# A change to a kernel

A Trainium2 kernel in raw Bass. Each change is traced through the code before it is run; then its result is given, and at the end why.

## The inputs

From the reference program:

~~~python
D_MODEL = 1024
BATCH = 1
SEQ = 512
DEPTH = 1
D_MIX = D_MODEL
D_HG = D_MIX // 2
HG_HEAD_DIM = 128
HG_HEADS = D_HG // HG_HEAD_DIM
D_RG = D_MIX - D_HG
RG_BLOCKS = 8
RG_BLOCK_DIM = D_RG // RG_BLOCKS
RG_CONV_W = 4
RG_CONV_LEFT = RG_CONV_W // 2
RG_C = 8.0
D_FF = 2816
CHUNK = 64
EPS = 1e-6
N_MOD = 9
IN_COLS = 5 * D_HG + 2 * D_RG
kernel_name = "hymba_hgrn2_rglru_macaron_adaln"
~~~

The reference program's inputs, by name, type and shape:

~~~text
x: float32 [1, 512, 1024]
c: float32 [1, 1024]
w_ada: float32 [1, 1024, 9216]
b_ada: float32 [1, 9216]
ffn1_norm: float32 [1, 1024]
ffn1_w1: float32 [1, 1024, 2816]
ffn1_w3: float32 [1, 1024, 2816]
ffn1_w2: float32 [1, 2816, 1024]
mix_norm: float32 [1, 1024]
w_in: float32 [1, 1024, 3584]
hg_lb_fwd: float32 [2, 512]
hg_lb_bwd: float32 [2, 512]
hg_out_norm: float32 [1, 128]
rg_conv_w: float32 [1, 4, 512]
rg_conv_b: float32 [1, 512]
rg_wa_fwd: float32 [1, 8, 64, 64]
rg_ba_fwd: float32 [1, 512]
rg_wx_fwd: float32 [1, 8, 64, 64]
rg_bx_fwd: float32 [1, 512]
rg_lam_fwd: float32 [1, 512]
rg_wa_bwd: float32 [1, 8, 64, 64]
rg_ba_bwd: float32 [1, 512]
rg_wx_bwd: float32 [1, 8, 64, 64]
rg_bx_bwd: float32 [1, 512]
rg_lam_bwd: float32 [1, 512]
w_out: float32 [1, 1024, 1024]
ffn2_norm: float32 [1, 1024]
ffn2_w1: float32 [1, 1024, 2816]
ffn2_w3: float32 [1, 1024, 2816]
ffn2_w2: float32 [1, 2816, 1024]
final_norm: float32 [1024]
~~~

## The kernel

This version passes the check below. Parts that the changes do not touch are left out, as marked.

~~~python
from contextlib import ExitStack
import numpy as np
import concourse.bass as bass
from concourse import mybir
F32 = mybir.dt.float32
F32R = mybir.dt.float32r
U8 = mybir.dt.uint8
ALU = mybir.AluOpType
ACT = mybir.ActivationFunctionType
P = 128
T = 512
D = 1024
FF = 2816
KD = D // P
KF = FF // P
TC = T // P
HEADS = 4
RT = 4
N_MOD = 9
EPS = 1e-6
UNIT = KD * P
# ... lines 22 to 29 left out
N_UNITS = U_FFN2 + 3 * KF
# ... lines 31 to 33 left out
           + [(w, 3) for w in "qfb"] + [("gate", 2), ("gate", 3)])
EVACS = [sum(w != "v" for w, _ in Z_UNITS[:m + 1]) for m in range(len(Z_UNITS))]
TANH_MIN = -1.0 + 2.0 ** -24
OUT_BLOCKS = ([(k, o) for k in range(6) for o in range(4)] + [(k, o) for k in range(5) for o in (4, 5)]
# ... lines 38 to 43 stand in the diff
_at = 0
for _name, _n in (("c", 8), ("b_ada", 72), ("norm0", 8), ("norm1", 8), ("norm2", 8), ("norm3", 8),
                  ("lb", 16), ("hg_norm", 1), ("conv_w", 16), ("conv_b", 4), ("ba", 8), ("bx", 8), ("lam", 8)):
    VEC[_name] = _at
    _at += _n
N_VEC = _at
def build(nc, xt, wu, wada, vecs_in, bd_in, consts_in, out):
    with ExitStack() as ctx:
        place = [nc.sbuf_base + (-nc.sbuf_base) % 64]
        def at(name, shape, dt, offset):
            n = int(np.prod(shape[1:])) * (1 if dt == U8 else 4)
            return nc.alloc_sbuf_tensor_at(name, shape, dt, offset=offset), offset + (n + 63) // 64 * 64
# ... lines 56 to 58 left out
        def sem(name):
            return ctx.enter_context(nc.semaphore(name))
        x = sb("x", [P, KD, T])
        h_at = place[0]
        hhi = sb("hhi", [P, KD, T], F32R)
        hlo = sb("hlo", [P, KD, T], F32R)
        raw = sb("raw", [P, 2, UNIT])
        whi = sb("whi", [P, 2, UNIT], F32R)
        wlo = sb("wlo", [P, 2, UNIT], F32R)
        vecs = sb("vecs", [P, N_VEC])
        ident = sb("ident", [P, P])
        ones = sb("ones", [P, P])
        epst = sb("epst", [P, 1])
        cs = sb("cs", [P, KD])
        mods = sb("mods", [P, N_MOD * KD])
        scale = sb("scale", [P, 3 * KD])
# ... lines 75 to 78 left out
        tmp = sb("tmp", [P, 2, T])
        small = sb("small", [P, 136])
        sp4, nsp4 = small[:, 0:8], small[:, 8:16]
        lbm, omh = small[:, 16:24], small[:, 24:32]
        nomh, omk = small[:, 120:128], small[:, 128:136]
# ... lines 84 to 94 stand in the diff
        outt, _ = at("outt", [P, KD, T], F32, arena)
        yhi, _ = at("yhi", [P, KD, T], F32R, h_at)
        ylo, _ = at("ylo", [P, KD, T], F32R, h_at + KD * T * 4)
        off = arena
        vn, off = at("vn", [P, TC, T], F32, off)
        pt, off = at("pt", [P, TC * TC, P], F32, off)
        w3, off = at("w3", [P, 2, 3, T], F32, off)
        cum, off = at("cum", [P, 2, 2, T], F32, off)
        dif, off = at("dif", [P, 2, 2, T], F32, off)
        dec, off = at("dec", [P, 2, 2, T], F32, off)
        qk, off = at("qk", [P, 2, 2, T], F32, off)
        lg, off = at("lg", [P, 2 * 517], F32, off)
        far, off = at("far", [P, 4, P], F32, off)
        tot, off = at("tot", [P, 2, TC], F32, off)
        etot, off = at("etot", [P, 2, 2, TC], F32, off)
        lgend, off = at("lgend", [P, TC], F32, off)
        masks, off = at("masks", [P, 7, P], U8, off)
        resets, off = at("resets", [P, T], F32, off)
        osb, osq = tmp[:, 0, :], tmp[:, 1, :]
        sg, off = at("sg", [P, HEADS, T], F32, off)
        xc, off = at("xc", [P, RT, T], F32, off)
        rxp, off = at("rxp", [P, RT, T + 4], F32, off)
        hr, _ = at("hr", [P, RT, T], F32, off - RT * (T + 4) * 4)
        gg, _ = at("gg", [P, RT, T], F32, off)
        ra, off = at("ra", [P, RT, T], F32, off)
        on, _ = at("on", [P, HEADS, T], F32, off)
        rt, off = at("rt", [P, RT, T], F32, off)
        ri, off = at("ri", [P, RT, T], F32, off)
        mask_f = dif[:].rearrange("p a l t -> p (a l t)")[:, 0:7 * P]
        a2 = tmp
        bd, off = at("bd", [P, 4, RT, P], F32, off)
# ... lines 126 to 137 stand in the diff
        ones_set, cs_done, small_done = sem("ones_set"), sem("cs_done"), sem("small_done")
        ada_added, mod_summed, mod_ready = sem("ada_added"), sem("mod_summed"), sem("mod_ready")
        cols_ready = sem("cols_ready")
        sq_done, sq_added, sq_used = sem("sq_done"), sem("sq_added"), sem("sq_used")
        rms_done, rinv_done = sem("rms_done"), sem("rinv_done")
        diag_done, rb_done, htmp_done = sem("diag_done"), sem("rb_done"), sem("htmp_done")
        hhi_done, hlo_done = sem("hhi_done"), sem("hlo_done")
        zq_done, gelu_done = sem("zq_done"), sem("gelu_done")
        silu_done, gate_prod, ghi_done, glo_done = sem("silu_done"), sem("gate_prod"), sem("ghi_done"), sem("glo_done")
        x_ready, out_ready, stored = sem("x_ready"), sem("out_ready"), sem("stored")
# ... lines 148 to 161 left out
        def vec(name, i=0, n=1):
            return vecs[:, VEC[name] + i:VEC[name] + i + n]
        def mod(name, i=0, n=1):
            m = MODS.index(name) * KD + i
            return mods[:, m:m + n]
        SHIFT = ("sh1", "sh2", "sh3")
        STEPS = 4 + len(LEVELS)
# ... lines 169 to 179 left out
            g = STEPS * h + s - n
            return (g // STEPS, g % STEPS) if g >= 0 else None
        block = ctx.enter_context(nc.Block())
        @block.sync
# ... lines 184 to 201 stand in the diff
                                  ).then_inc(raw_loaded[s], 16)
            for d in range(KD):
                sp_.wait_ge(out_ready, d + 1)
                sp_.dma_start(out[d * P:(d + 1) * P, :], outt[:, d, :]).then_inc(stored, 16)
            sp_.wait_ge(stored, 16 * KD)
        @block.gpsimd
        def _(pool):
            def add_squares(n, part):
                if part == 0:
                    pool.wait_ge(sq_done, KD * n + 4)
                    nc.gpsimd.tensor_tensor(sq[:, 0:2, :], sq[:, 0:2, :], sq[:, 2:4, :], ALU.add).then_inc(sq_added, 1)
                    pool.wait_ge(sq_added, 4 * n + 1)
                    nc.gpsimd.tensor_tensor(sq[:, 0, :], sq[:, 0, :], sq[:, 1, :], ALU.add).then_inc(sq_added, 1)
                else:
                    pool.wait_ge(sq_done, KD * n + 6)
                    nc.gpsimd.tensor_tensor(sq[:, 0, :], sq[:, 0, :], sq[:, 1, :], ALU.add).then_inc(sq_added, 1)
# ... lines 218 to 236 stand in the diff
            add_squares(1, 1)
            pool.wait_ge(unit_used, U_MIX)
            pool.wait_ge(sq_used, 3 * 2)
            pool.dma_start(bd[:], bd_in).then_inc(mix_loaded, 16)
            pool.dma_start(mask_f, consts_in[:, P + T:P + T + 7 * P]).then_inc(mix_loaded, 16)
            pool.dma_start(resets[:], consts_in[:, P:P + T]).then_inc(mix_loaded, 16)
# ... lines 243 to 251 left out
            for h in range(HEADS):
# ... lines 253 to 260 left out
                for i, hw in enumerate(LEVELS):
# ... lines 262 to 268 left out
                    nc.gpsimd.tensor_tensor(d5[:, :, :, 0, :], ref, c5[:, :, :, 0, :],
                                            ALU.subtract).then_inc(dif_done, 1)
# ... lines 271 to 274 left out
                    square_a(1, 3)
            for n in (2, 3):
                add_squares(n, 0)
                add_squares(n, 1)
        @block.scalar
        def _(act):
            def hi(j, slot):
                act.wait_ge(raw_loaded[slot], 16 * (j + 1))
                if not (isinstance(j, int) and j == 0):
                    act.wait_ge(unit_used, 2 * j + (slot - 1))
                nc.scalar.activation(whi[:, slot, :], raw[:, slot, :], ACT.Copy).then_inc(hi_done, 1)
            def hi_u(u):
# ... lines 287 to 319 stand in the diff
            def ffn_up(n):
                for fp in range(2):
                    up_step(n, fp, fp, 0)
                nc.scalar.preload_act_table(ACT.Silu)
                with act.Fori(1, KF // 2) as i:
                    for fp in range(2):
                        up_step(n, 2 * i + fp, fp, i)
# ... lines 327 to 332 stand in the diff
                    hi_u(u + 2)
                    if half:
                        for d in range(4):
                            square(norm, d)
                    with act.Fori(0, (PAIR_UNITS if half else HALF_UNITS - 1) // 2) as i:
# ... lines 338 to 340 left out
                for d in range(4, KD):
                    if d < 7:
                        hi_u(u + PAIR_UNITS + d - 2)
                    square(norm, d)
                root(norm)
# ... lines 346 to 362 stand in the diff
            zi = {u: m for m, u in enumerate(Z_UNITS)}
            def z_bank(m):
                act.wait_ge(unit_used, U_MIX + m + 1)
                return bank[m % 2]
# ... lines 367 to 556 left out
        def _(dve):
            def lo(j, slot):
                dve.wait_ge(hi_done, 2 * j + (slot + 1))
                nc.vector.tensor_tensor(wlo[:, slot, :], raw[:, slot, :], whi[:, slot, :],
                                        ALU.subtract).then_inc(lo_done, 1)
            def lo_u(u):
# ... lines 563 to 579 stand in the diff
                else:
# ... lines 581 to 589 stand in the diff
                dve.wait_ge(r_done, n + 1)
                nc.vector.tensor_tensor(diag[:], ident[:].unsqueeze(1).broadcast_to([P, TC, P]),
# ... lines 592 to 602 stand in the diff
                        nc.vector.scalar_tensor_tensor(tmp[:, d % 2, :], x[:, d, :], scale[:, KD * n + d:KD * n + d + 1],
                                                       rb(n), ALU.mult, ALU.mult).then_inc(htmp_done, 1)
                    if d:
                        dve.wait_ge(hhi_done, KD * n + d)
                        nc.vector.scalar_tensor_tensor(hlo[:, d - 1, :], tmp[:, (d - 1) % 2, :], mod(SHIFT[n], d - 1),
                                                       hhi[:, d - 1, :], ALU.add, ALU.subtract).then_inc(hlo_done, 1)
# ... lines 609 to 615 stand in the diff
                dve.wait_ge(silu_done, f + (KF * n + 1))
# ... lines 617 to 623 stand in the diff
                                        ALU.subtract).then_inc(glo_done, 1)
                for k in ks[2:4]:
                    ada_add(mod_j, k)
            def update(n, d, src):
                if n == 1:
                    dve.wait_ge(unit_used, U_OUT + max(OUT_BLOCKS.index((KD - 1, d)) // 8 + 1, 5 + (d > 1)))
                else:
                    dve.wait_ge(unit_used, (U_FFN1, U_FFN2)[n // 2] + 2 * KF + HALF_UNITS
                                + (0 if d < 4 else PAIR_UNITS + d - 3))
                nc.vector.scalar_tensor_tensor(x[:, d, :], src, gates[:, KD * n + d:KD * n + d + 1], x[:, d, :],
# ... lines 634 to 640 stand in the diff
                    nc.vector.scalar_tensor_tensor(scale[:, KD * (n + 1):KD * (n + 2)], mod(sc, 0, KD), 1.0,
                                                   vec(f"norm{n + 1}", 0, KD), ALU.add, ALU.mult).then_inc(cols_ready, 1)
# ... lines 643 to 649 stand in the diff
                    if n == 0 and half == 0:
                        small_values()
                    if half:
                        for d in range(4):
# ... lines 654 to 680 left out
            def small_values():
# ... lines 682 to 699 left out
                step(nc.vector.tensor_tensor(lb_e[:, 8:16], lb_e[:, 8:16], t8, ALU.mult))
                step(nc.vector.tensor_tensor(t9, lb_e[:, 0:8], lb_e[:, 8:16], ALU.add))
                step(nc.vector.tensor_tensor(t9, t9, lb_e[:, 0:8], ALU.subtract))
                step(nc.vector.tensor_scalar(omh, t9, -0.5, 0.5, ALU.mult, ALU.add))
# ... lines 704 to 732 stand in the diff
            h_split(1)
            zi = {u: m for m, u in enumerate(Z_UNITS)}
            nc.vector.memset(rxp[:, :, 0:2], 0.0).then_inc(rxp_zero, 1)
            nc.vector.memset(rxp[:, :, 2 + T:4 + T], 0.0).then_inc(rxp_zero, 1)
            conv = [0]
            def convolve(ct):
                dve.wait_ge(z_evac, ct + 1)
                dve.wait_ge(rxp_zero, 2)
                for j in range(4):
                    tap = vec("conv_w", 4 * j + ct)
                    src = rxp[:, ct, j:j + T]
                    if j == 0:
                        ins = nc.vector.tensor_scalar(xc[:, ct, :], src, tap, vec("conv_b", ct), ALU.mult, ALU.add)
                    else:
                        ins = nc.vector.scalar_tensor_tensor(xc[:, ct, :], src, tap, xc[:, ct, :], ALU.mult, ALU.add)
# ... lines 748 to 930 left out
            y_lower(6)
            rms_inverse(3, orms_done, orinv_done, odiag_done)
            o_norm(3)
# ... lines 934 to 940 stand in the diff
                update(1, d, bank[d])
            rms_inverse(2, rms_done, rinv_done, diag_done)
            lo_u(U_OUT + 9)
            h_split(2)
# ... lines 945 to 950 left out
            dve.wait_ge(rb_done, 4)
            for d in range(KD):
                nc.vector.scalar_tensor_tensor(outt[:, d, :], x[:, d, :], vec("norm3", d), rb(3), ALU.mult,
# ... lines 954 to 961 stand in the diff
            def up_step(n, f, fp, i):
                j = (U_FFN1, U_FFN2)[n] // 2 + 2 * i + fp
                if isinstance(f, int) and f == 0:
                    for t in range(KD + 2):
                        for s, k in ((0, t), (1, t - 2)):
                            if not 0 <= k < KD:
                                continue
                            if k == 0:
                                pe.wait_ge(lo_done, 2 * j + 1 + s)
                            if s == 0:
                                pe.wait_ge(hlo_done, KD * (0, 2)[n] + k + 1)
                            ins = three(bank[2 * s], s, k * P, hhi[:, k, :], hlo[:, k, :], k == 0, k == KD - 1)
                            if k == KD - 1:
                                ins.then_inc(unit_used, 1)
                    return
                for s in range(2):
                    pe.wait_ge(lo_done, 2 * j + (s + 1))
                    if not (isinstance(f, int) and f < 2) or n:
                        pe.wait_ge((silu_done, gate_prod)[s], f + (KF * n - 1))
                    for k in range(KD):
# ... lines 982 to 990 stand in the diff
                ins.then_inc(mod_summed, 1)
            def down_unit(half, slot, rhs, first, last, wait_for):
                wait_for()
                for t in range(2):
                    rhi, rlo = rhs(t)
                    for d in range(4):
                        ins = three(bank[(4, 0)[half] + d], slot, (4 * t + d) * P, rhi, rlo, first and t == 0,
                                    last and t == 1)
                ins.then_inc(unit_used, 1)
            def rhs_of(k):
                return lambda t: tuple(g[:, bass.ds(k + t, 1), :].rearrange("p a t -> p (a t)") for g in (ghi, glo))
            def ffn_down(n):
                u0 = (U_FFN1, U_FFN2)[n] + 2 * KF
                for half in range(2):
                    u = u0 + HALF_UNITS * half
                    def wait_for(u=u, half=half):
# ... lines 1007 to 1013 stand in the diff
                    with pe.Fori(0, (PAIR_UNITS - 1 if half else HALF_UNITS - 3) // 2) as i:
                        for s in range(2):
                            v = u + 1 + s
                            def wait_in(v=v, s=s, half=half):
                                pe.wait_ge(lo_done, 2 * i + (v + 1))
                                if half == 0:
                                    pe.wait_ge(glo_done, 4 * i + (KF * n + 4 + 2 * s))
                            down_unit(half, v % 2, rhs_of(4 * i + (2 + 2 * s)), False, False, wait_in)
# ... lines 1022 to 1036 left out
            def norm_sums(n, part):
                if part == 0 and n:
                    pe.wait_ge(x_ready, KD * (n - 1) + 4)
                if part < 2:
                    pe.wait_ge(sq_added, 4 * n + 2 + 2 * part)
                else:
                    pe.wait_ge(sq_done, KD * n + 8)
                slot = (0, 0, 3)[part]
                for c in range(TC):
                    ins = nc.tensor.matmul(sums(n)[:, c:c + 1], sq[:, slot, c * P:(c + 1) * P], ones[:, 0:1],
                                           start=(part == 0 and c == 0), stop=(part == 2), skip_group_check=True)
                ins.then_inc(sq_used, 1)
            def keep_busy(b, n):
                for _ in range(n):
                    nc.tensor.matmul(bank[b][:, 0:P], ident[:], ones[:], start=True, stop=True)
# ... lines 1052 to 1059 left out
            def norm_rb(n):
                pe.wait_ge(diag_done, n + 1)
                nc.tensor.matmul(rb(n), ones[:], diag[:].rearrange("p c t -> p (c t)"), start=True,
                                 stop=True).then_inc(rb_done, 1)
# ... lines 1064 to 1087 stand in the diff
            norm_turn(1, 5)
            zi = {u: m for m, u in enumerate(Z_UNITS)}
            def z_half(m, part):
                u = U_MIX + m
                what, i = Z_UNITS[m]
                if part == 0:
                    pe.wait_ge(lo_done, u + 1)
                if what == "v":
# ... lines 1096 to 1101 left out
                    for c in range(TC):
                        dst, cc = bank[2 + c], slice(c * P, (c + 1) * P)
# ... lines 1104 to 1248 left out
def layout(inputs):
# ... lines 1250 to 1254 left out
        units.append(np.stack([_col_units(w1), _col_units(w3)], axis=1).reshape(2 * KF, P, UNIT))
# ... lines 1256 to 1259 left out
    z = _col_units(w_in)
    units.append(np.stack([v[t] if what == "v" else z[Z_COLUMN[what] // P + t] for what, t in Z_UNITS]))
    w_out = i["w_out"][0]
    units.append(_block_units(np.concatenate([w_out[T:], w_out[:T]]), OUT_BLOCKS))
# ... lines 1264 to 1269 stand in the diff
            _cols(i["hg_out_norm"][0]), _cols(i["rg_conv_w"][0].reshape(-1)), _cols(i["rg_conv_b"][0])]
    for a, b in (("rg_ba_fwd", "rg_ba_bwd"), ("rg_bx_fwd", "rg_bx_bwd"), ("rg_lam_fwd", "rg_lam_bwd")):
        vecs += [_cols(i[a][0]), _cols(i[b][0])]
    bd = np.zeros((P, 4, RT, P), np.float32)
# ... lines 1274 to 1296 left out
~~~

## The check

Each version is built for the chip and then run in the instruction-level simulator with its race detector on. The run must end, and the outputs must be finite and agree with the reference within bounds. A version can fail by a data race, a semaphore race, a deadlock, NaN or inf, wrong values, a read of memory that it has not written, or a refusal by the build. The simulator fills memory that was never written with NaN and refuses most reads of bytes that still belong to an earlier tile.

## Change 1, to the kernel above

~~~diff
--- before.py
+++ after.py
@@ -38,6 +38,8 @@
               + [(k, o) for k in (6, 7) for o in range(4)] + [(k, o) for k in (5, 6, 7) for o in (4, 5)]
               + [(k, o) for o in (6, 7) for k in range(KD)])
 Z_COLUMN = {"q": 0, "f": 512, "b": 1024, "v": 1536, "g": 2048, "rx": 2560, "gate": 3072}
+BLOCKS = 4
+ON_PE = (4, 2, 2, 0)
 MODS = ("sc1", "sh1", "g1", "sh2", "sc2", "g2", "sh3", "sc3", "g3")
 MOD_AT = {"sh1": 0, "sc1": 1, "g1": 2, "sh2": 3, "sc2": 4, "g2": 5, "sh3": 6, "sc3": 7, "g3": 8}
 VEC = {}
@@ -84,11 +86,17 @@
         half_b, half_gain = small[:, 56:72], small[:, 72:73]
         arena = place[0]
         off = arena
+        early, off = at("early", [P, BLOCKS, KD, T], F32, off)
+        raw2, off = at("raw2", [P, 2, UNIT], F32, off)
+        whi2, off = at("whi2", [P, 2, UNIT], F32R, off)
+        wlo2, off = at("wlo2", [P, 2, UNIT], F32R, off)
+        off = arena
         ghi, off = at("ghi", [P, KF, T], F32R, off)
         glo, off = at("glo", [P, KF, T], F32R, off)
         sq, off = at("sq", [P, 4, T], F32, off)
         silu_sb, off = at("silu_sb", [P, T], F32, off)
         g32, off = at("g32", [P, T], F32, off)
+        sq0, _ = at("sq0", [P, KD, T], F32, off)
         ada, off = at("ada", [P, 4, D], F32, off)
         acc, off = at("acc", [P, D], F32, off)
         fin, off = at("fin", [P, D], F32, off)
@@ -126,12 +134,21 @@
         psum = ctx.enter_context(nc.psum_tensor("psum", [P, 8, T], F32))
         bank = [psum[:, b, :] for b in range(8)]
         modp = psum[:, 5, 0:8]
+        xr, rbs = sq, g32
+        def modq(q):
+            return bank[(5, 4)[q % 2]][:, 0:4]
+        def of_block(t, q):
+            return t[:, 0:2 * KD].rearrange("p (m d) -> p m d", m=2)[:, :, 2 * q:2 * q + 2]
         def sums(n):
             return bank[(6, 6, 0, 6, 7)[n]][:, 0:TC]
         def rb(n):
             return bank[(7, 7, 1, 7, 7)[n]]
-        vecs_loaded, x_loaded, mix_loaded = sem("vecs_loaded"), sem("x_loaded"), sem("mix_loaded")
-        ada_first = [sem(f"ada_first{i}") for i in range(4)]
+        vecs_loaded, mix_loaded = sem("vecs_loaded"), sem("mix_loaded")
+        x_loaded = [sem(f"x_loaded{i}") for i in range(4)]
+        first_loaded = [sem(f"first_loaded{i}") for i in range(4 * BLOCKS)]
+        first_added, block_summed, block_ready, xr_done = (sem("first_added"), sem("block_summed"), sem("block_ready"),
+                                                           sem("xr_done"))
+        rb_copied = sem("rb_copied")
         ada_loaded = [sem(f"ada_loaded{i}") for i in range(4)]
         raw_loaded = [sem(f"raw_loaded{i}") for i in range(2)]
         hi_done, lo_done, unit_used = sem("hi_done"), sem("lo_done"), sem("unit_used")
@@ -184,18 +201,19 @@
         def _(sp_):
             sp_.dma_start(vecs[:], vecs_in).then_inc(vecs_loaded, 16)
             sp_.dma_start(ident[:], consts_in[:, 0:P]).then_inc(vecs_loaded, 16)
-            for k in range(4):
-                sp_.dma_start(ada[:, k, :], wada[k]).then_inc(ada_first[k], 16)
-            for i in range(2):
-                n = KD // 2
-                sp_.dma_start(x[:, n * i:n * i + n, :], xt[T * i:T * i + T].rearrange("(d p) t -> p d t", p=P)
-                              ).then_inc(x_loaded, 16)
-            for k in range(4, 16):
-                sp_.wait_ge(ada_added, k - 3)
-                sp_.dma_start(ada[:, k % 4, :], wada[k]).then_inc(ada_first[k % 4], 16)
-            for u in range(2):
-                sp_.dma_start(raw[:, u, :], wu[u]).then_inc(raw_loaded[u], 16)
-            with sp_.Fori(1, N_UNITS // 2) as j:
+            for i in range(4):
+                n = KD // 4
+                sp_.dma_start(x[:, n * i:n * i + n, :], xt[n * P * i:n * P * i + n * P].rearrange("(d p) t -> p d t", p=P)
+                              ).then_inc(x_loaded[i], 16)
+            for q in range(BLOCKS):
+                for i in range(4):
+                    n = 4 * q + i
+                    sp_.dma_start(early[:, q, 2 * i:2 * i + 2, :].rearrange("p k c -> p (k c)"), wada[n]
+                                  ).then_inc(first_loaded[n], 16)
+                if q < 2:
+                    for u in range(2):
+                        sp_.dma_start((raw, raw2)[q][:, u, :], wu[2 * q + u]).then_inc(raw_loaded[u], 16)
+            with sp_.Fori(2, N_UNITS // 2) as j:
                 for s in range(2):
                     sp_.wait_ge(lo_done, 2 * j + (s - 1))
                     sp_.dma_start(raw[:, s, :], wu[bass.ds(2 * j + s, 1)].rearrange("a p n -> p (a n)")
@@ -218,19 +236,30 @@
                     pool.wait_ge(sq_done, KD * n + 7)
                     pool.wait_ge(sq_added, 4 * n + 3)
                     nc.gpsimd.tensor_tensor(sq[:, 0, :], sq[:, 0, :], sq[:, 2, :], ALU.add).then_inc(sq_added, 1)
-            add_squares(0, 0)
-            add_squares(0, 1)
+            def lower(u, raw, up, low):
+                pool.wait_ge(hi_done, u + 1)
+                nc.gpsimd.tensor_tensor(low[:, u % 2, :], raw[:, u % 2, :], up[:, u % 2, :], ALU.subtract
+                                        ).then_inc(lo_done, 1)
+            def x_rooted(d):
+                nc.gpsimd.tensor_tensor(xr[:, d - 4, :], x[:, d, :], rbs[:], ALU.mult).then_inc(xr_done, 1)
+            for u in range(2):
+                lower(u, raw, whi, wlo)
+            pool.wait_ge(rb_copied, 1)
+            x_rooted(4)
+            x_rooted(5)
+            for u in range(2, 4):
+                lower(u, raw2, whi2, wlo2)
+            x_rooted(6)
+            x_rooted(7)
+            pool.wait_ge(sq_added, 4)
+            pool.wait_ge(first_loaded[-1], 16)
             for k in range(8):
-                pool.wait_ge(ada_added, 13 + k)
+                if k >= 4:
+                    pool.wait_ge(ada_added, k - 3)
                 pool.dma_start(ada[:, k % 4, :], wada[16 + k]).then_inc(ada_loaded[k % 4], 16)
-                if k == 3:
-                    for u in range(2):
-                        pool.wait_ge(hi_done, u + 1)
-                        nc.gpsimd.tensor_tensor(wlo[:, u, :], raw[:, u, :], whi[:, u, :], ALU.subtract
-                                                ).then_inc(lo_done, 1)
             with pool.Fori(3, N_MOD) as j:
                 for k in range(8):
-                    pool.wait_ge(ada_added, 8 * j + (k - 3))
+                    pool.wait_ge(ada_added, 8 * j + (k - 19))
                     pool.dma_start(ada[:, k % 4, :], wada[bass.ds(8 * j + k, 1)].rearrange("a p n -> p (a n)")
                                    ).then_inc(ada_loaded[k % 4], 16)
             add_squares(1, 0)
@@ -287,33 +316,57 @@
                 if u < N_UNITS:
                     hi(u // 2, u % 2)
             def square(n, d):
-                if n == 0:
-                    act.wait_ge(x_loaded, 16 * 2)
-                else:
-                    act.wait_ge(x_ready, KD * (n - 1) + d + 1)
-                if d >= 4:
-                    act.wait_ge(sq_used, 3 * n + 1)
-                elif n:
-                    act.wait_ge(sq_used, 3 * n)
+                act.wait_ge(x_ready, KD * (n - 1) + d + 1)
+                act.wait_ge(sq_used, 3 * n + (d >= 4))
                 nc.scalar.activation(sq[:, d % 4, :], x[:, d, :], ACT.Square).then_inc(sq_done, 1)
             def root(n):
                 act.wait_ge(sq_used, 3 * (n + 1))
                 nc.scalar.activation(rms[:], sums(n), ACT.Sqrt, bias=epst[:], scale=1.0 / D).then_inc(rms_done, 1)
+            def first_square(d):
+                act.wait_ge(x_loaded[d // 2], 16)
+                nc.scalar.activation(sq0[:, d, :], x[:, d, :], ACT.Square).then_inc(sq_done, 1)
+            def hi_extra(slot):
+                act.wait_ge(raw_loaded[slot], 32)
+                nc.scalar.activation(whi2[:, slot, :], raw2[:, slot, :], ACT.Copy).then_inc(hi_done, 1)
+            def first_h(d):
+                q = d // 2
+                if d < 4:
+                    act.wait_ge(block_ready, 2 * q + 1)
+                    act.wait_ge(htmp_done, d + 1)
+                    nc.scalar.activation(hhi[:, d, :], tmp[:, d % 2, :], ACT.Identity, bias=mod("sh1", d)
+                                         ).then_inc(hhi_done, 1)
+                else:
+                    act.wait_ge(block_ready, 2 * q + 2)
+                    act.wait_ge(xr_done, d - 3)
+                    nc.scalar.activation(hhi[:, d, :], xr[:, d - 4, :], ACT.Identity, bias=mod("sh1", d),
+                                         scale=scale[:, d:d + 1]).then_inc(hhi_done, 1)
+                    act.wait_ge(hlo_done, d - 1)
+                    nc.scalar.activation(tmp[:, d % 2, :], xr[:, d - 4, :], ACT.Identity, bias=mod("sh1", d),
+                                         scale=scale[:, d:d + 1]).then_inc(htmp_done, 1)
             def h_upper(n):
-                if n == 0:
-                    act.wait_ge(mod_ready, 2)
                 for d in range(KD):
                     act.wait_ge(htmp_done, KD * n + d + 1)
                     nc.scalar.activation(hhi[:, d, :], tmp[:, d % 2, :], ACT.Identity,
                                          bias=mod(SHIFT[n], d)).then_inc(hhi_done, 1)
+            def hi_second(slot):
+                act.wait_ge(raw_loaded[slot], 48)
+                act.wait_ge(unit_used, slot + 1)
+                nc.scalar.activation(whi[:, slot, :], raw[:, slot, :], ACT.Copy).then_inc(hi_done, 1)
             def up_step(n, f, fp, i):
                 j = (U_FFN1, U_FFN2)[n] // 2 + 2 * i + fp
-                hi(j + 1, 0)
+                is_early = isinstance(f, int) and KF * n + f < 2
+                if not is_early:
+                    hi(j + 1, 0)
+                elif f:
+                    hi_second(0)
                 act.wait_ge(unit_used, 2 * j + 1)
                 if not (isinstance(f, int) and KF * n + f == 0):
                     act.wait_ge(gate_prod, f + KF * n)
                 nc.scalar.activation(silu_sb[:], bank[fp], ACT.Silu).then_inc(silu_done, 1)
-                hi(j + 1, 1)
+                if not is_early:
+                    hi(j + 1, 1)
+                elif f:
+                    hi_second(1)
                 act.wait_ge(gate_prod, f + (KF * n + 1))
                 nc.scalar.activation(ghi[:, bass.ds(f, 1), :].rearrange("p a t -> p (a t)"), g32[:],
                                      ACT.Copy).then_inc(ghi_done, 1)
@@ -327,6 +380,10 @@
             def ffn_down(n):
                 norm = (1, 3)[n]
                 u0 = (U_FFN1, U_FFN2)[n] + 2 * KF
+                if n == 0:
+                    act.wait_ge(small_done, 1)
+                    nc.scalar.activation(small[:, 32:40], small[:, 32:40], ACT.Exp).then_inc(cs_done, 1)
+                    nc.scalar.activation(small[:, 40:56], small[:, 40:56], ACT.Exp).then_inc(cs_done, 1)
                 nc.scalar.preload_act_table(ACT.Sqrt)
                 for half in range(2):
                     u = u0 + HALF_UNITS * half
@@ -346,17 +403,21 @@
                 hi_u(u + HALF_UNITS + 1)
             act.wait_ge(vecs_loaded, 32)
             nc.scalar.activation(cs[:], vec("c", 0, 8), ACT.Silu).then_inc(cs_done, 1)
-            act.wait_ge(small_done, 1)
-            nc.scalar.activation(small[:, 32:40], small[:, 32:40], ACT.Exp).then_inc(cs_done, 1)
-            nc.scalar.activation(small[:, 40:56], small[:, 40:56], ACT.Exp).then_inc(cs_done, 1)
             nc.scalar.preload_act_table(ACT.Sqrt)
             for d in range(KD):
-                square(0, d)
+                first_square(d)
             act.wait_ge(ones_set, 2)
             root(0)
             hi(0, 0)
+            first_h(0)
+            act.wait_ge(rb_done, 1)
+            nc.scalar.activation(rbs[:], rb(0), ACT.Copy).then_inc(rb_copied, 1)
             hi(0, 1)
-            h_upper(0)
+            first_h(1)
+            hi_extra(0)
+            hi_extra(1)
+            for d in range(2, KD):
+                first_h(d)
             ffn_up(0)
             ffn_down(0)
             h_upper(1)
@@ -563,17 +624,14 @@
                 if u < N_UNITS:
                     lo(u // 2, u % 2)
             def ada_add(j, k):
-                if isinstance(j, int) and j < 2:
-                    dve.wait_ge(ada_first[k % 4], 32 * j + 16 * (k // 4 + 1))
-                else:
-                    dve.wait_ge(ada_loaded[k % 4], 32 * j + (16 * (k // 4 + 1) - 64))
-                if not (isinstance(j, int) and j == 0 and k == 0):
-                    dve.wait_ge(ada_added, 8 * j + k)
+                dve.wait_ge(ada_loaded[k % 4], 32 * j + (16 * (k // 4 + 1) - 64))
+                if not (isinstance(j, int) and j == 2 and k == 0):
+                    dve.wait_ge(ada_added, 8 * j + (k - 16))
                 dst = acc
                 if k == 7:
                     dst = fin
-                    if not (isinstance(j, int) and j == 0):
-                        dve.wait_ge(mod_summed, 1 * j)
+                    if not (isinstance(j, int) and j == 2):
+                        dve.wait_ge(mod_summed, j - 2)
                 if k == 0:
                     nc.vector.tensor_scalar(dst[:], ada[:, k % 4, :], cs[:, k:k + 1], None,
                                             ALU.mult).then_inc(ada_added, 1)
@@ -581,9 +639,57 @@
                     nc.vector.scalar_tensor_tensor(dst[:], ada[:, k % 4, :], cs[:, k:k + 1], acc[:], ALU.mult,
                                                    ALU.add).then_inc(ada_added, 1)
             def mod_bias(j):
-                dve.wait_ge(mod_summed, j + 1)
+                dve.wait_ge(mod_summed, j - 1)
                 nc.vector.tensor_tensor(mods[:, bass.ds(8 * j, 8)], modp, vecs[:, bass.ds(8 * j + VEC["b_ada"], 8)],
                                         ALU.add).then_inc(mod_ready, 1)
+            def add_first_squares(i):
+                dve.wait_ge(sq_done, 4 * i + 4)
+                a = 4 * i
+                nc.vector.tensor_tensor(sq0[:, a:a + 2, :], sq0[:, a:a + 2, :], sq0[:, a + 2:a + 4, :], ALU.add
+                                        ).then_inc(sq_added, 1)
+                dve.wait_ge(sq_added, 2 * i + 1)
+                nc.vector.tensor_tensor(sq0[:, a, :], sq0[:, a, :], sq0[:, a + 1, :], ALU.add).then_inc(sq_added, 1)
+            def block_add(q, k):
+                n = sum(KD - ON_PE[i] for i in range(q)) + k - ON_PE[q]
+                half = slice(T * (q % 2), T * (q % 2) + T)
+                dve.wait_ge(first_loaded[4 * q + k // 2], 16)
+                dst = acc[:, half]
+                if k == KD - 1:
+                    dst = fin[:, half]
+                    if q >= 2:
+                        dve.wait_ge(block_summed, q - 1)
+                if k == ON_PE[q]:
+                    if q >= 2:
+                        dve.wait_ge(first_added, n)
+                    nc.vector.tensor_scalar(dst, early[:, q, k, :], cs[:, k:k + 1], None, ALU.mult).then_inc(first_added, 1)
+                else:
+                    dve.wait_ge(first_added, n)
+                    nc.vector.scalar_tensor_tensor(dst, early[:, q, k, :], cs[:, k:k + 1], acc[:, half], ALU.mult,
+                                                   ALU.add).then_inc(first_added, 1)
+            def block_columns(q):
+                dve.wait_ge(block_summed, q + 1)
+                nc.vector.tensor_tensor(of_block(mods, q), modq(q).rearrange("p (m d) -> p m d", m=2),
+                                        of_block(vecs[:, VEC["b_ada"]:VEC["b_ada"] + 2 * KD], q), ALU.add
+                                        ).then_inc(block_ready, 1)
+                dve.wait_ge(block_ready, 2 * q + 1)
+                d = 2 * q
+                nc.vector.scalar_tensor_tensor(scale[:, d:d + 2], mod("sc1", d, 2), 1.0, vec("norm0", d, 2), ALU.add,
+                                               ALU.mult).then_inc(block_ready, 1)
+            def first_tmp(d):
+                dve.wait_ge(block_ready, 2 * (d // 2) + 2)
+                if d >= 2:
+                    dve.wait_ge(hlo_done, d - 1)
+                nc.vector.scalar_tensor_tensor(tmp[:, d % 2, :], x[:, d, :], scale[:, d:d + 1], rb(0), ALU.mult,
+                                               ALU.mult).then_inc(htmp_done, 1)
+            def first_lower(d):
+                dve.wait_ge(hhi_done, d + 1)
+                if d < 4:
+                    nc.vector.scalar_tensor_tensor(hlo[:, d, :], tmp[:, d % 2, :], mod("sh1", d), hhi[:, d, :], ALU.add,
+                                                   ALU.subtract).then_inc(hlo_done, 1)
+                else:
+                    dve.wait_ge(htmp_done, d + 1)
+                    nc.vector.tensor_tensor(hlo[:, d, :], tmp[:, d % 2, :], hhi[:, d, :], ALU.subtract
+                                            ).then_inc(hlo_done, 1)
             def rms_inverse(n, done, r_done, d_done):
                 dve.wait_ge(done, n + 1)
                 nc.vector.reciprocal(rinv[:], rms[:]).then_inc(r_done, 1)
@@ -592,11 +698,8 @@
                                         rinv[:].unsqueeze(2).broadcast_to([P, TC, P]), ALU.mult).then_inc(d_done, 1)
             def h_split(n):
                 dve.wait_ge(rb_done, n + 1)
-                dve.wait_ge(cols_ready, 2 * n + 1)
+                dve.wait_ge(cols_ready, 2 * n)
                 for d in range(KD + 1):
-                    if n == 0 and d == 1:
-                        mod_bias(1)
-                        dve.wait_ge(mod_ready, 2)
                     if d < KD:
                         if d >= 2:
                             dve.wait_ge(hlo_done, KD * n + d - 1)
@@ -609,7 +712,9 @@
             def up_step(n, f, fp, i, mod_j=None):
                 j = (U_FFN1, U_FFN2)[n] // 2 + 2 * i + fp
                 ks = range(4 * fp, 4 * fp + 4) if mod_j is not None else ()
-                lo(j + 1, 0)
+                after_first = not (isinstance(f, int) and KF * n + f == 0)
+                if after_first:
+                    lo(j + 1, 0)
                 for k in ks[0:2]:
                     ada_add(mod_j, k)
                 dve.wait_ge(unit_used, 2 * j + 2)
@@ -617,7 +722,8 @@
                 if not (isinstance(f, int) and KF * n + f == 0):
                     dve.wait_ge(glo_done, f + KF * n)
                 nc.vector.tensor_tensor(g32[:], silu_sb[:], bank[2 + fp], ALU.mult).then_inc(gate_prod, 1)
-                lo(j + 1, 1)
+                if after_first:
+                    lo(j + 1, 1)
                 dve.wait_ge(ghi_done, f + (KF * n + 1))
                 nc.vector.tensor_tensor(glo[:, bass.ds(f, 1), :].rearrange("p a t -> p (a t)"), g32[:],
                                         ghi[:, bass.ds(f, 1), :].rearrange("p a t -> p (a t)"),
@@ -634,7 +740,7 @@
                                                ALU.mult, ALU.add).then_inc(x_ready, 1)
             def columns(n):
                 g, sc = ("g1", "g2", "g3")[n], ("sc2", "sc3")[n] if n < 2 else None
-                dve.wait_ge(mod_ready, N_MOD)
+                dve.wait_ge(mod_ready, N_MOD - 2)
                 nc.vector.tensor_scalar(gates[:, KD * n:KD * n + KD], mod(g, 0, KD), (0.5, 1.0, 0.5)[n], None,
                                         ALU.mult).then_inc(cols_ready, 1)
                 if sc:
@@ -643,7 +749,7 @@
             def ffn_down(n):
                 branch, u0 = (0, 2)[n], (U_FFN1, U_FFN2)[n] + 2 * KF
                 columns(branch)
-                dve.wait_ge(cols_ready, (3, 6)[n])
+                dve.wait_ge(cols_ready, (2, 5)[n])
                 for half in range(2):
                     u = u0 + HALF_UNITS * half
                     lo_u(u + 2)
@@ -704,29 +810,37 @@
                 step(nc.vector.tensor_tensor(lbm, t9, omh, ALU.add))
                 nc.vector.tensor_scalar(nomh, omh, -1.0, None, ALU.mult)
                 nc.vector.tensor_scalar(omk, lbm, -1.0, 1.0, ALU.mult, ALU.add).then_inc(small_done, 1)
+            add_first_squares(0)
             dve.wait_ge(cs_done, 1)
-            for k in range(8):
-                ada_add(0, k)
-            for k in range(8):
-                ada_add(1, k)
-                if k == 3:
-                    mod_bias(0)
-                if k == 4:
-                    rms_inverse(0, rms_done, rinv_done, diag_done)
-            dve.wait_ge(mod_ready, 1)
-            nc.vector.scalar_tensor_tensor(scale[:, 0:KD], mod("sc1", 0, KD), 1.0, vec("norm0", 0, KD), ALU.add,
-                                           ALU.mult).then_inc(cols_ready, 1)
-            h_split(0)
+            block_add(0, 4)
+            add_first_squares(1)
+            for k in range(5, KD):
+                block_add(0, k)
+            rms_inverse(0, rms_done, rinv_done, diag_done)
+            block_columns(0)
+            dve.wait_ge(rb_done, 1)
+            for q in range(BLOCKS):
+                if q:
+                    for k in range(ON_PE[q], KD):
+                        block_add(q, k)
+                    block_columns(q)
+                if q < 2:
+                    first_tmp(2 * q)
+                    first_tmp(2 * q + 1)
+                first_lower(2 * q)
+                first_lower(2 * q + 1)
             for fp in range(2):
-                up_step(0, fp, fp, 0, 2)
-            with dve.Fori(1, 7) as i:
+                up_step(0, fp, fp, 0)
+            for fp in range(2):
+                up_step(0, 2 + fp, fp, 1, 2)
+            with dve.Fori(2, 8) as i:
                 for fp in range(2):
-                    up_step(0, 2 * i + fp, fp, i, i + 2)
-                mod_bias(i + 1)
+                    up_step(0, 2 * i + fp, fp, i, i + 1)
+                mod_bias(i)
             for fp in range(2):
-                up_step(0, 14 + fp, fp, 7)
+                up_step(0, 16 + fp, fp, 8)
             mod_bias(8)
-            with dve.Fori(8, KF // 2) as i:
+            with dve.Fori(9, KF // 2) as i:
                 for fp in range(2):
                     up_step(0, 2 * i + fp, fp, i)
             ffn_down(0)
@@ -934,7 +1048,7 @@
             lo_u(U_OUT + 5)
             y_lower(7)
             columns(1)
-            dve.wait_ge(cols_ready, 5)
+            dve.wait_ge(cols_ready, 4)
             for d in range(KD):
                 if d in (0, 4, 7):
                     lo_u(U_OUT + (6 if d == 0 else 7 if d == 4 else 8))
@@ -954,8 +1068,8 @@
                                                ALU.mult).then_inc(out_ready, 1)
         @block.tensor
         def _(pe):
-            def three(dst, slot, col, rhi, rlo, start, stop):
-                a, b = whi[:, slot, col:col + P], wlo[:, slot, col:col + P]
+            def three(dst, slot, col, rhi, rlo, start, stop, up=whi, low=wlo):
+                a, b = up[:, slot, col:col + P], low[:, slot, col:col + P]
                 nc.tensor.matmul(dst, a, rhi, start=start, stop=False)
                 nc.tensor.matmul(dst, a, rlo, start=False, stop=False)
                 return nc.tensor.matmul(dst, b, rhi, start=False, stop=stop)
@@ -982,9 +1096,9 @@
                         ins = three(bank[2 * s + fp], s, k * P, hhi[:, k, :], hlo[:, k, :], k == 0, k == KD - 1)
                     ins.then_inc(unit_used, 1)
             def mod_sum(j):
-                pe.wait_ge(ada_added, 8 * j + 8)
-                if not (isinstance(j, int) and j == 0):
-                    pe.wait_ge(mod_ready, 1 * j)
+                pe.wait_ge(ada_added, 8 * j - 8)
+                if not (isinstance(j, int) and j == 2):
+                    pe.wait_ge(mod_ready, j - 2)
                 for t in range(KD):
                     ins = nc.tensor.matmul(modp[:, t:t + 1], fin[:, t * P:(t + 1) * P], ones[:, 0:1], start=True,
                                            stop=True)
@@ -1007,7 +1121,7 @@
                         pe.wait_ge(lo_done, u + 1)
                         if half == 0:
                             pe.wait_ge(glo_done, KF * n + 2)
-                            pe.wait_ge(mod_ready, N_MOD)
+                            pe.wait_ge(mod_ready, N_MOD - 2)
                         else:
                             pe.wait_ge(glo_done, KF * n + KF)
                     down_unit(half, u % 2, rhs_of(0), True, False, wait_for)
@@ -1064,24 +1178,80 @@
             pe.wait_ge(vecs_loaded, 32)
             pe.wait_ge(ones_set, 2)
             pe.wait_ge(sq_done, 1)
-            keep_busy(4, 11)
-            norm_sums(0, 0)
-            mod_sum(0)
-            keep_busy(4, 7)
-            norm_sums(0, 1)
-            norm_sums(0, 2)
-            keep_busy(4, 3)
+            def block_direct(q, k):
+                pe.wait_ge(cs_done, 1)
+                pe.wait_ge(first_loaded[4 * q + k // 2], 16)
+                if q >= 2 and k == 0:
+                    pe.wait_ge(block_ready, 2 * q - 3)
+                for c in range(4):
+                    nc.tensor.matmul(modq(q)[:, c:c + 1], early[:, q, k, c * P:(c + 1) * P], cs[:, k:k + 1],
+                                     start=(k == 0 and c == 0), stop=False, skip_group_check=True)
+            def block_sums(q):
+                pe.wait_ge(first_added, sum(KD - n for n in ON_PE[:q + 1]))
+                if q >= 2:
+                    pe.wait_ge(block_ready, 2 * q - 3)
+                for c in range(4):
+                    ins = nc.tensor.matmul(modq(q)[:, c:c + 1], fin[:, T * (q % 2) + c * P:T * (q % 2) + (c + 1) * P],
+                                           ones[:, 0:1], start=(ON_PE[q] == 0 and c == 0), stop=(c == 3),
+                                           skip_group_check=True)
+                ins.then_inc(block_summed, 1)
+            def first_norm_sums(i):
+                pe.wait_ge(sq_added, 2 * i + 2)
+                for c in range(TC):
+                    ins = nc.tensor.matmul(sums(0)[:, c:c + 1], sq0[:, 4 * i, c * P:(c + 1) * P], ones[:, 0:1],
+                                           start=(i == 0 and c == 0), stop=(i == 1), skip_group_check=True)
+                ins.then_inc(sq_used, 1 + i)
+            def first_unit(u, ks):
+                pe.wait_ge(lo_done, u + 1)
+                up, low = ((whi, wlo), (whi2, wlo2))[u // 2]
+                for k in ks:
+                    pe.wait_ge(hlo_done, k + 1)
+                    ins = three(bank[2 * (u % 2) + u // 2], u % 2, k * P, hhi[:, k, :], hlo[:, k, :], k == 0, k == KD - 1,
+                                up, low)
+                if KD - 1 in ks:
+                    ins.then_inc(unit_used, 1)
+            keep_busy(7, 16)
+            block_direct(0, 0)
+            block_direct(0, 1)
+            first_norm_sums(0)
+            block_direct(0, 2)
+            block_direct(0, 3)
+            first_norm_sums(1)
+            keep_busy(7, 4)
+            block_sums(0)
             norm_rb(0)
-            keep_busy(4, 8)
-            mod_sum(1)
-            keep_busy(4, 8)
+            keep_busy(4, 10)
+            first_unit(0, range(0, 2))
+            block_direct(1, 0)
+            block_direct(1, 1)
+            first_unit(1, range(0, 2))
+            block_sums(1)
+            block_direct(2, 0)
+            block_direct(2, 1)
+            for k in range(2, 4):
+                for u in range(2):
+                    first_unit(u, range(k, k + 1))
+            first_unit(2, range(0, 4))
+            block_sums(2)
+            first_unit(3, range(0, 4))
+            for k in range(4, 6):
+                for u in range(2):
+                    first_unit(u, range(k, k + 1))
+            block_sums(3)
+            for u in range(2, 4):
+                first_unit(u, range(4, 6))
+            for u in range(4):
+                first_unit(u, range(6, 8))
             for fp in range(2):
-                up_step(0, fp, fp, 0)
-            with pe.Fori(1, 8) as i:
+                up_step(0, 2 + fp, fp, 1)
+            up_step(0, 4, 0, 2)
+            mod_sum(2)
+            up_step(0, 5, 1, 2)
+            with pe.Fori(3, 9) as i:
                 up_step(0, 2 * i, 0, i)
-                mod_sum(i + 1)
+                mod_sum(i)
                 up_step(0, 2 * i + 1, 1, i)
-            with pe.Fori(8, KF // 2) as i:
+            with pe.Fori(9, KF // 2) as i:
                 for fp in range(2):
                     up_step(0, 2 * i + fp, fp, i)
             ffn_down(0)
@@ -1264,6 +1434,8 @@
     ffn(i["ffn2_w1"][0], i["ffn2_w3"][0], i["ffn2_w2"][0])
     order = [MOD_AT[m] for m in MODS]
     wada = i["w_ada"][0].reshape(KD, P, N_MOD, D).transpose(2, 0, 1, 3)[order].reshape(N_MOD * KD, P, D)
+    head = wada[:2 * KD].reshape(2, 4, 2, P, BLOCKS, 2 * P).transpose(4, 1, 3, 2, 0, 5).reshape(4 * BLOCKS, P, D)
+    wada = np.concatenate([head, wada[2 * KD:]])
     vecs = [_cols(i["c"][0]), _cols(i["b_ada"][0].reshape(N_MOD, D)[order].reshape(-1)),
             _cols(i["ffn1_norm"][0]), _cols(i["mix_norm"][0]), _cols(i["ffn2_norm"][0]), _cols(i["final_norm"]),
             _cols(i["hg_lb_fwd"][0]), _cols(i["hg_lb_bwd"][0]), _cols(i["hg_lb_fwd"][1]), _cols(i["hg_lb_bwd"][1]),
~~~

### Trace

1. Hunks in order.
- Constants `BLOCKS`, `ON_PE`.
- SBUF: `early`, `raw2`, `whi2`, `wlo2` at arena; `sq0` at the offset of `ada`.
- PSUM: `modq` in banks 5/4, `rb(0)` in bank 7; `xr=sq`, `rbs=g32`.
- Semaphores: four `x_loaded`, sixteen `first_loaded`, plus `first_added`, `block_summed`, `block_ready`, `xr_done`, `rb_copied`.
- Sync: `raw` and `raw2` DMAs both on `raw_loaded[u]`; Fori from 2.
- Pool: `lower` for four units, `x_rooted`, `ada` DMAs shifted by 16.
- ACT: `first_square`, `first_h`, `hi_extra`, `hi_second`, `rbs` copy, Exps moved to `ffn_down(0)`.
- DVE: block functions, `ada_add` from j=2, thresholds lowered.
- PE: block sums, `first_unit`, moved `mod_sum`.
- Layout: `head` permutation.

2. Space and overlays. `early` is 4·8·512·4 = 65536 bytes and the three pair buffers add 8192 each, giving 90112. `ghi`+`glo` is 2·22·2048 = 90112. `sq0` (16384) sits exactly on `ada` (16384). Could ghi/glo writes hit live early data? The first `ghi` write follows `gate_prod` 1, which follows DVE's `pe` count `unit_used` 2. PE has by then passed every block_direct and block_sums. wlo2/whi2 lie at glo rows 14 to 21, and up_step 14 is far beyond units 2 and 3. Closed.

3. `ada` DMA against `sq0` reads by PE: Pool first passes `pool.wait_ge(rb_copied, 1)`. That follows rb_done, diag_done, rms_done and root(0)'s `sq_used` 3 (1 from i=0, 2 from i=1). Both PE reads are finished.

4. Head layout: rows (m, i, k, P, block, 256) are transposed to (block, i, P, k, m, 256). Tile n=4q+i holds two k rows, each of m×256 columns. `early[:, q, 2i:2i+2, :]` matches, and columns c=0,1 are sc1 for d=2q,2q+1 and c=2,3 are sh1. `of_block` splits likewise. Values agree.

5. Block accumulation. q=0: `start` at k=0,c=0 clears bank 5's bits; the other columns then overwrite on first touch and add later. block_sums(0) adds DVE's four rows. q=2 re-enters bank 5 after `block_ready` 1, the read by block_columns(0). q=3 has ON_PE 0, so block_sums(3) starts bank 4 after `block_ready` 3. `keep_busy(4, 10)` precedes block 1 on the same engine. DVE counts are 4, 10, 16, 24 for `first_added`, matching the `n` sums. fin's halves are reused after block_summed 1 and 2. Sound.

6. raw_loaded. Sync issues, with no wait between, `sp_.dma_start((raw, raw2)[q][:, u, :], wu[2 * q + u]).then_inc(raw_loaded[u], 16)` for q=0 and q=1. For u=0, unit 0 into `raw[:,0]` and unit 2 into `raw2[:,0]` both raise `raw_loaded[0]`. ACT's `hi(0, 0)` does `act.wait_ge(raw_loaded[slot], 16 * (j + 1))`, that is 16. Is the second DMA held until that wait is met? Between the two stand only dma_starts: unit 1's load and the four `early` loads of q=1. None waits on hi_done or lo_done. Before the change, unit 2's load stood in the Fori with j=1, waiting `lo_done` 1, which implied the 16 had been consumed.

7. Does one queue order them? The Trainium skill's DMA page says completion is not FIFO per issuing engine, that up to 16 engines each post +1, and that two in-flight DMAs sharing a semaphore let a wait for the first one's multiple pass early. So 16 can be composed of increments from unit 0 and unit 2, and `raw[:,0]` may be incomplete. The same holds for slot 1. `hi_extra` at 32 is a full total and is safe. Unit 4's load waits `lo_done` 3, hence after unit 2's 32 was met; the 48 wait is safe too. The fault is exactly the 16 wait.

8. lo_done from two engines: Pool makes 1..4; DVE's first lo is `lo(2,0)` after `unit_used` 2. PE waited `lo_done` 4 in first_unit(3, range(0,4)) before any unit_used, so those increments are ordered. `hi_second(0)` makes hi_done 5, as lo(2,0) expects.

9. h split: htmp_done 1..4 come from DVE and 5..8 from ACT, ordered since ACT waited 4. ACT's tmp write at d=4 waits `hlo_done` 3, the last reader of slot 0. `x_rooted` reads rbs after `rb_copied`; ACT waits xr_done 1..4. PE's banks 0, 2, 1, 3 for units 0..3 match `bank[2*s+fp]`. No wait cycle: block_sums(2) needs DVE q=2 adds only, and first_unit(·,4:6) needs hlo 6 from q=2.

10. Bank 7: after htmp_done 1, ACT does hhi[0] and then copies `rb(0)`, while DVE's first_tmp(1) also reads `rb(0)`. Nothing orders those reads. The PSUM page counts read against read on one bank and quadrant as a collision. This is a second fault, possible rather than certain, and met after hi(0,0).

11. mod sums: mod_bias(2..8) gives 7 = N_MOD-2. mod_sum(3) waits ada_added 16 and mod_ready 1. Pool j=3,k=0 waits ada_added 5, the reader of slot 0's k=4. cols_ready drops by one throughout. Exps: ACT waits small_done 1 ahead of hi_u(u+2), and DVE's lo_u(u+2) precedes small_values. The old ACT prologue also waited 1 while small_values sat in ffn_down, so an earlier increment must exist among the left-out lines. Those lines are unseen; no cycle shows.

12. Weighing: step 6's wait is open to mixed increments on every schedule and is met at ACT's first weight split, before step 10's bank overlap. The forecast is a semaphore race on `raw_loaded`, with the bank 7 conflict as the runner-up.

Verdict before the run: it fails with a semaphore race (chance of passing: 20 in 100).

### Result

The version failed with a semaphore race.

~~~text
SemaphoreRace: Activation (I-466) waits for semaphore $131 raw_loaded0 >= 16, which can be met by SP (I-121) (incremented it to 16) and also by SP (I-127) (incremented it to 32): on hardware the wait may pass after either.
~~~

## Trying a fix

Step 6 found this fault. Activation's wait for raw_loaded0 at 16 belongs to `hi(0, 0)`; SP's increment to 16 is the load of unit 0, and its increment to 32 is the load of unit 2 into `raw2`. Slot 1 has the same pairing through units 1 and 3.

~~~diff
--- before.py
+++ after.py
@@ -152,4 +152,5 @@
         ada_loaded = [sem(f"ada_loaded{i}") for i in range(4)]
         raw_loaded = [sem(f"raw_loaded{i}") for i in range(2)]
+        raw2_loaded = [sem(f"raw2_loaded{i}") for i in range(2)]
         hi_done, lo_done, unit_used = sem("hi_done"), sem("lo_done"), sem("unit_used")
         ones_set, cs_done, small_done = sem("ones_set"), sem("cs_done"), sem("small_done")
@@ -213,5 +214,6 @@
                 if q < 2:
                     for u in range(2):
-                        sp_.dma_start((raw, raw2)[q][:, u, :], wu[2 * q + u]).then_inc(raw_loaded[u], 16)
+                        sp_.dma_start((raw, raw2)[q][:, u, :], wu[2 * q + u]
+                                      ).then_inc((raw_loaded, raw2_loaded)[q][u], 16)
             with sp_.Fori(2, N_UNITS // 2) as j:
                 for s in range(2):
@@ -309,5 +311,5 @@
         def _(act):
             def hi(j, slot):
-                act.wait_ge(raw_loaded[slot], 16 * (j + 1))
+                act.wait_ge(raw_loaded[slot], 16 if isinstance(j, int) and j == 0 else 16 * j)
                 if not (isinstance(j, int) and j == 0):
                     act.wait_ge(unit_used, 2 * j + (slot - 1))
@@ -327,5 +329,5 @@
                 nc.scalar.activation(sq0[:, d, :], x[:, d, :], ACT.Square).then_inc(sq_done, 1)
             def hi_extra(slot):
-                act.wait_ge(raw_loaded[slot], 32)
+                act.wait_ge(raw2_loaded[slot], 16)
                 nc.scalar.activation(whi2[:, slot, :], raw2[:, slot, :], ACT.Copy).then_inc(hi_done, 1)
             def first_h(d):
@@ -350,5 +352,5 @@
                                          bias=mod(SHIFT[n], d)).then_inc(hhi_done, 1)
             def hi_second(slot):
-                act.wait_ge(raw_loaded[slot], 48)
+                act.wait_ge(raw_loaded[slot], 32)
                 act.wait_ge(unit_used, slot + 1)
                 nc.scalar.activation(whi[:, slot, :], raw[:, slot, :], ACT.Copy).then_inc(hi_done, 1)
~~~

Units 2 and 3 get their own semaphores, so 16 on `raw_loaded` can only come from units 0 and 1. The pair at j of 2 or more is then load number j of its slot: 32 in `hi_second`, 16 * j in `hi`. A left-out wait on `raw_loaded` would now be one load too high. The unordered bank 7 reads of step 10 remain and may show if the check reports two reads; two more semaphores should fit. Chance of passing: 72 in 100.

The patched version failed with a data race.

~~~text
PsumBankConflict: PSUM bank conflict (core 0): Activation READ(psum) and the earlier DVE READ(psum) both use PSUM bank 7, partitions 0-31, and nothing orders them: the earlier instruction is DVE instruction #21 and engine Activation is only synchronized with DVE instructions through #20. Two engines may not access one 2048-byte PSUM bank within the same 32-partition quadrant at the same time, reads included and whether or not their bytes overlap (here partitions 0-127 on DVE and 0-127 on Activation): the bank is one single-ported RAM per partition and the hardware does not arbitrate. On trn2 the NEFF runs to completion and NRT reports TRAINIUM_NC_ERROR_TYPE_PSUM_COLLISION (NRT_EXEC_COMPLETED_WITH_ERR, code 1004), a colliding read can return corrupted data and a colliding Activation or DVE write is mostly dropped; measured for every pairing of a PE write, an Activation read or write and a DVE read or write in one block, clean across quadrants and across banks. Order the two with a semaphore wait, or put them on different banks. (neuron-cc's scheduler fences such pairs, in a pass conco
~~~

### A second try, on top of the first

The run shows that the semaphore race is gone and that the bank overlap of step 10, which it hid, is next. In bank 7 Activation reads `rb(0)` for the `rbs` copy, after `first_h(0)` waited `htmp_done` 1. That wait covers `first_tmp(0)`, likely DVE instruction #20. `first_tmp(1)`, likely #21, reads `rb(0)` too, and nothing orders it against the copy. The change set this off by adding the copy. A repair has to keep the copy apart from all four DVE reads of `rb(0)`. Waiting for the last of them would hang: `first_tmp(2)` waits `hlo_done` 1, which `first_h(0)` and the later splits feed, while block order holds the rest. Copying first needs only `rb_done`; DVE then waits `rb_copied` before its first read, and `first_h(0)` moves behind the copy.

~~~diff
--- before.py
+++ after.py
@@ -412,7 +412,7 @@
             root(0)
             hi(0, 0)
-            first_h(0)
             act.wait_ge(rb_done, 1)
             nc.scalar.activation(rbs[:], rb(0), ACT.Copy).then_inc(rb_copied, 1)
+            first_h(0)
             hi(0, 1)
             first_h(1)
@@ -821,5 +821,5 @@
             rms_inverse(0, rms_done, rinv_done, diag_done)
             block_columns(0)
-            dve.wait_ge(rb_done, 1)
+            dve.wait_ge(rb_copied, 1)
             for q in range(BLOCKS):
                 if q:
~~~

The copy now precedes `first_tmp(0)` to `first_tmp(3)` through `rb_copied`, and the PE write precedes the copy through `rb_done`. No cycle appears: the copy needs `hi(0, 0)` and `norm_rb(0)`, and DVE has issued `diag` and `block_columns(0)` before its new wait. Banks 4 and 5 are fenced by `block_ready`. What remains is a third fault hidden behind this one or in left-out lines. Chance of passing: 80 in 100.

The patched version passed the check.

The pass confirms both repairs together: `raw2` loads on their own semaphores, and the `rbs` copy ahead of every DVE read of `rb(0)`. The patched version was not run on a chip. Both faults are cured. Given up is overlap: `first_tmp(0)` now waits behind `hi(0, 0)` and the copy. "Waiting for the last of them would hang" holds where the copy stood; placed after `first_h(3)`, that wait shows no cycle. Where it stood, the cycle would run through `first_lower(1)`, which waits for `hhi_done` 2 from `first_h(1)` behind the copy, and not through `hlo_done` 1, for which `first_h(0)` ahead of the copy is enough. #20 and #21 stayed guesses.

## Why change 1 failed

The deciding rule is from the Trainium skill's DMA page: the engines of one DMA finish separately, so two DMAs in flight on one semaphore can fill a wait before the first has landed. A chip could therefore split stale `raw` bytes, so the harm is real. Before the change, unit 2's load stood in `Fori(1, ...)` behind `lo_done` >= 1, which needs `hi_done` 1 and so the met wait.

The second fault rests on the PSUM page: ScalarE and VectorE may not use one bank within the same quadrant at once, two reads included. The kernel before the change had no `rbs` copy: in the printed norm 0 code only DVE read `rb(0)`, so the pair could not arise there. The copy waited for `htmp_done` 1, which covers one DVE read, while DVE could already be in the next.

The trace in hindsight. Steps 6 and 7 decided the first failure: two loads, no wait between, and a 16 wait that both can fill. The message confirms this for slot 0; slot 1 has the same shape. Step 10 named the second fault, which the next run met in bank 7. `first_tmp(2)` and `first_tmp(3)` did not share it: DVE reaches them after `first_lower(1)`, whose wait for `hhi_done` 2 is met only by `first_h(1)`, which followed the copy on ACT. Step 11's earlier `small_done` increment rested on left-out lines; the pass of the patched version shows that the moved Exps do not deadlock there.

To carry over. When a load is pulled ahead of a loop into a second buffer, check whether the wait it leaves behind separated two DMAs on one semaphore. If both can now be in flight, the lower threshold no longer proves that the first has landed. When an engine gains a read of a PSUM bank, order it against other engines' accesses to the same quadrants of that bank, reads as well as writes.
